# A change to a kernel

A Trainium2 kernel in raw Bass. Each change is traced through the code before it is run; then its result is given, and at the end why.

## The inputs

From the reference program:

~~~python
D_MODEL = 1024
BATCH = 1
SEQ = 256
DEPTH = 2
DEC_BATCH = 8
DEC_SEQ = 1
PAST_LEN = 2048
PAGE_SIZE = 128
D_CONV = D_MODEL // 2
CONV_W = 3
RET_HEADS = 4
RET_DK = 128
RET_DV = 128
D_RET = RET_HEADS * RET_DK
RET_CHUNK = 128
ROPE_BASE = 10000.0
D_FF = 3584
N_EXPERTS = 8
TOP_K = 2
D_EXPERT = 3584
D_PLE = 256
EPS = 1e-6
N_IN = 3 * D_CONV + 4 * D_RET + 2 * D_MODEL
N_DENSE = (DEPTH + 1) // 2
N_MOE = DEPTH // 2
kernel_name = "hybrid_conv_retention_moe_decoder_step"
_drawn_inputs = setup_inputs
def setup_inputs(seed: int = 0) -> dict:
    key = jax.random.key(seed)
    ks = jax.random.split(key, 32)
    f32 = jnp.float32
    nrm = lambda k, shape, scale: jax.random.normal(k, shape, f32) * scale
    gain = lambda k, shape: 1.0 + 0.02 * jax.random.normal(k, shape, f32)
    return {
        "x_prompt": nrm(ks[0], (BATCH, SEQ, D_MODEL), 1.0),
        "x_sample": nrm(ks[1], (DEC_BATCH, DEC_SEQ, D_MODEL), 1.0),
        "state_conv": nrm(ks[2], (DEPTH, DEC_BATCH, CONV_W - 1, D_CONV), 1.0),
        "state_ret": nrm(ks[3], (DEPTH, DEC_BATCH, RET_HEADS, RET_DK, RET_DV), 0.1),
        "p_prompt": nrm(ks[4], (DEPTH, BATCH, SEQ, D_PLE), 1.0),
        "p_sample": nrm(ks[5], (DEPTH, DEC_BATCH, DEC_SEQ, D_PLE), 1.0),
        "norm_mix_g": gain(ks[6], (DEPTH, D_MODEL)),
        "w_in": nrm(ks[7], (DEPTH, D_MODEL, N_IN), D_MODEL ** -0.5),
        "conv_w": nrm(ks[8], (DEPTH, CONV_W, D_CONV), CONV_W ** -0.5),
        "w_conv_out": nrm(ks[9], (DEPTH, D_CONV, D_MODEL), D_CONV ** -0.5),
        "w_ret_out": nrm(ks[10], (DEPTH, RET_HEADS * RET_DV, D_MODEL), (RET_HEADS * RET_DV) ** -0.5),
        "w_o": nrm(ks[11], (DEPTH, D_MODEL, D_MODEL), D_MODEL ** -0.5),
        "norm_ffn_g": gain(ks[12], (DEPTH, D_MODEL)),
        "w_dense_gu": nrm(ks[13], (N_DENSE, D_MODEL, 2 * D_FF), D_MODEL ** -0.5),
        "w_dense_down": nrm(ks[14], (N_DENSE, D_FF, D_MODEL), D_FF ** -0.5),
        "w_router": nrm(ks[15], (N_MOE, D_MODEL, N_EXPERTS), D_MODEL ** -0.5),
        "w_exp_gu": nrm(ks[16], (N_MOE, N_EXPERTS, D_MODEL, 2 * D_EXPERT), D_MODEL ** -0.5),
        "w_exp_down": nrm(ks[17], (N_MOE, N_EXPERTS, D_EXPERT, D_MODEL), D_EXPERT ** -0.5),
        "norm_ple_g": gain(ks[18], (DEPTH, D_MODEL)),
        "w_ple": nrm(ks[19], (DEPTH, D_PLE, D_MODEL), D_PLE ** -0.5),
        "w_ple_gate": nrm(ks[20], (DEPTH, D_MODEL, D_MODEL), D_MODEL ** -0.5),
        "norm_final_g": gain(ks[21], (D_MODEL,)),
    }
def setup_inputs(seed=0):
    import zlib
    import numpy as np
    out = dict(_drawn_inputs(seed))
    spreads = {}
    factors = {'norm_ple_g': 5.186, 'norm_final_g': 2.73}
    for name, (base, spread) in spreads.items():
        noise = np.random.default_rng([zlib.crc32(name.encode()), seed]).standard_normal(out[name].shape)
        drawn = base * np.exp(spread * noise) if base else spread * noise
        out[name] = __import__('jax').numpy.asarray(drawn.astype(out[name].dtype))
    for name, factor in factors.items():
        out[name] = (out[name] * factor).astype(out[name].dtype)
    return out
~~~

## The kernel

This version passes the check below. Parts that the changes do not touch are left out, as marked.

~~~python
import numpy as np
import concourse.bass as bass
from concourse import mybir
from contextlib import ExitStack
D = 1024
SEQ = 256
NB = 8
T = SEQ + NB
KT = D // 128
DC = 512
NH = 4
DK = 128
DR = NH * DK
# ... lines 14 to 17 left out
EPS = 1e-6
PAST = 2048
TT = 88
CH = 2048
RAW, CAST = 6, 3
AHEAD = 2
RING = 3
LINE = 0
C_ID, C_ONE, C_CENT = 0, 128, 256
C_COS, C_SIN = 384, 384 + T
C_DEC = C_SIN + T
C_KD = C_DEC + NH * SEQ
C_EYE24 = C_KD + NH * 2
# ... lines 31 to 37 left out
GAMMA = [1.0 - 2.0 ** (-5.0 - h) for h in range(NH)]
def constants():
# ... lines 40 to 42 left out
    c[:, C_CENT:C_CENT + 128] = np.eye(128) - 1.0 / DK
    half = DK // 2
    inv = (10000.0 ** (-np.arange(half) / half)).astype(np.float32)
    pos = np.concatenate([np.arange(SEQ), np.full(NB, PAST)]).astype(np.float32)
# ... lines 47 to 52 left out
    l = np.arange(SEQ)[None, :]
    s = DK ** -0.5
    for h in range(NH):
        lg = float(np.log(np.float32(GAMMA[h])))
        d = np.where(l >= m, np.exp(np.maximum(l - m, 0) * lg), 0.0) * s
        c[:, C_DEC + h * SEQ:C_DEC + (h + 1) * SEQ] = d
        for i in range(2):
            c[:, C_KD + 2 * h + i] = np.exp((SEQ - 1 - 128 * i - m[:, 0]) * lg) * s
# ... lines 61 to 99 left out
GAIN = {0: 0, 3: 8, 1: 16, 4: 24, 2: 32, 5: 40, 6: 48}
CONVW = 56
def program(nc, A, O):
# ... lines 103 to 106 left out
    with es:
        def sb(name, shape, dt=F32):
            return es.enter_context(nc.sbuf_tensor(name, shape, dt))
        def sem(name):
            return es.enter_context(nc.semaphore(name))
# ... lines 112 to 127 left out
        ub = sb("ub", [128, 4, 2 + SEQ])
        us = sb("us", [128, 4, NB])
# ... lines 130 to 137 left out
        scr = nc.alloc_sbuf_tensor_at("scr", [128, 20 * T], F32, offset=fr_at + 8 * T * 4)
# ... lines 139 to 143 left out
        PS = es.enter_context(nc.psum_tensor("PS", [128, 8, 512], F32))
        ident = con[:, C_ID:C_ID + 128]
        ones = con[:, C_ONE:C_ONE + 128]
        centre = con[:, C_CENT:C_CENT + 128]
        cos = con[:, C_COS:C_COS + T]
        sin = con[:, C_SIN:C_SIN + T]
        dec = con[:, C_DEC:C_DEC + NH * SEQ].rearrange("p (h l) -> p h l", h=NH)
# ... lines 151 to 165 left out
        def pg_tile(l, j):
            return pgt[:, j, :] if l == 0 else zt[:, 8 + j, :]
        xtok = z[:, 0:3 * D].rearrange("p (t f) -> p t f", t=3)
        praw = scr[:, 0:4 * T].rearrange("p (k t) -> p k t", k=4)
        CBt, CCt, CHt = zt[:, 0:4, :], zt[:, 4:8, :], zt[:, 8:12, :]
        Qt, Kt, Vt, Gt = zt[:, 12:16, :], zt[:, 16:20, :], zt[:, 20:24, :], zt[:, 24:28, :]
        rtmp = scr[:, 0:4 * T].rearrange("p (h t) -> p h t", h=4)
        ktok, vtok = scr[:, 0:256], scr[:, 256:512]
        sc = scr[:, 512:896]
        vd = fr[0:24, 8 * T + 896:8 * T + 1920].rearrange("p (b e) -> p b e", b=8)
        kraw = scr[0:24, 896:1024]
        kst = fr[0:24, 8 * T + 1920:8 * T + 2048]
        kst128 = fr[:, 8 * T + 1920:8 * T + 2048]
        vd128 = fr[:, 8 * T + 896:8 * T + 1920].rearrange("p (b e) -> p b e", b=8)
# ... lines 180 to 186 stand in the diff
        PG_BANK = (0, 1, 2, 4, 5, 6, 1, 2)
        PW1 = TB[1]["pw"]
        PW_BANK = ((PW1 - 3) % RING, (PW1 - 2) % RING)
        TOKL_BANK = (5, 6, (PW1 - 1) % RING)
        TOKENS = [(t, h) for h in range(2) for t in range(3)]
        def pw_bank(p):
            return PW_BANK[(p - PW1) % 2] if PW1 <= p < PW1 + 8 else p % RING
# ... lines 194 to 200 stand in the diff
        actT_h, actT_l = fr[:, act_at:act_at + 512], fr[:, act_at + 512:act_at + 1024]
        z_skip = (LINE - z_at) % 512 // 4
        gx = z[:, 3072 + z_skip:3072 + z_skip + D]
        hsum = scr[0:TT, 960:960 + 3 * D].rearrange("p (t f) -> p t f", t=3)
        NROW = 3 * TT + 128
        hrow = nc.dram_tensor("normed_rows", (3 * TT, D), F32, kind="Internal").ap()
        yrow = nc.dram_tensor("expert_rows", (NROW, D), F32, kind="Internal").ap()
        ys = z[:, 4096 + z_skip:4096 + z_skip + D]
        gh, gl = xh[:, 64:64 + D], xl[:, 0:D]
        yh, yl = xh[:, 64 + D:64 + 2 * D], xl[:, D:2 * D]
        sel = ph[0:TT, 0:2, :].rearrange("p a t -> p (a t)")[:, 0:384].rearrange("p (i s) -> p i s", i=3)
        selT = pl[:, 0, :]
        sgm, aam = z[:, z_skip:z_skip + 512], z[:, z_skip + 512:z_skip + 1024]
        rt = z[0:TT, 1600:2200]
# ... lines 215 to 233 left out
        pool_chain, dve_chain = sem("pool_chain"), sem("dve_chain")
        sq_ready, stat_ready, root_ready, rstd_ready = (sem("sq_ready"), sem("stat_ready"),
                                                        sem("root_ready"), sem("rstd_ready"))
        u_ready, y_conv, a32, a_hi, a_lo = (sem("u_ready"), sem("y_conv"), sem("a32"), sem("a_hi"),
                                            sem("a_lo"))
        cbt_ready, cout_sent = sem("cbt_ready"), sem("cout_sent")
        rope_ready, bank3_ready, vT_ready, ktok_ready, vtok_ready = (
            sem("rope_ready"), sem("bank3_ready"), sem("vT_ready"), sem("ktok_ready"), sem("vtok_ready"))
        score_ready, sc_ready, so_ready, so_sent = (
            sem("score_ready"), sem("sc_ready"), sem("so_ready"), sem("so_sent"))
        kv_outer, s_new = sem("kv_outer"), sem("s_new")
        s_in = [sem("s_in0"), sem("s_in1")]
        s_sent = [sem("s_sent0"), sem("s_sent1")]
# ... lines 247 to 254 stand in the diff
        psig = sem("psig")
        wr_hi, wr_lo = sem("wr_hi"), sem("wr_lo")
        tokh_ready, tokl_ready, tokh_done, tokl_done = (sem("tokh_ready"), sem("tokl_ready"),
                                                        sem("tokh_done"), sem("tokl_done"))
        logit_ready, route_act, route_dve, rank_ready, routed = (
            sem("logit_ready"), sem("route_act"), sem("route_dve"), sem("rank_ready"), sem("routed"))
        sel_ready, gath_ready, gx_left, gx_right = (sem("sel_ready"), sem("gath_ready"), sem("gx_left"),
                                                    sem("gx_right"))
        gT_ready, gh_done, gl_done = sem("gT_ready"), sem("gh_done"), sem("gl_done")
        zero_done, yrow_out, sidx_done, ys_done, ys_sent = (sem("zero_done"), sem("yrow_out"), sem("sidx_done"),
                                                                   sem("ys_done"), sem("ys_sent"))
        gone_done, row_done = sem("gone_done"), sem("row_done")
        acc_in, accT_ready, acc_added = sem("acc_in"), sem("accT_ready"), sem("acc_added")
# ... lines 268 to 283 left out
        epsb = sb("epsb", [128, 1])
# ... lines 285 to 291 left out
        scrt = scr[:, :].rearrange("p (t c) -> p t c", c=T)
# ... lines 293 to 447 left out
        def _(pool):
            n_chain = [0]
            def link(ins):
                n_chain[0] += 1
                ins.then_inc(pool_chain, 1)
                pool.wait_ge(pool_chain, n_chain[0])
            def squares(norm):
                tiles = KT
                for j in range(tiles):
                    pool.wait_ge(*x_at(norm, j))
                    if j == 0:
                        pool.wait_ge(stat_ready, turn_of(norm))
                        link(pool.tensor_tensor(sacc[:, :], x[:, 0, :], x[:, 0, :], ALU.mult))
                    else:
                        link(pool.tensor_tensor(sq[:, :], x[:, j, :], x[:, j, :], ALU.mult))
# ... lines 463 to 466 left out
                        else:
                            link(ins)
            def sums(norm):
                tiles = {0: 4, 6: 6}.get(norm, KT)
                for j in range(1, tiles):
# ... lines 472 to 479 left out
                    else:
                        link(ins)
# ... lines 482 to 485 left out
            for l in range(DEPTH):
# ... lines 487 to 502 left out
                pool.tensor_tensor(ub[:, :, 2:2 + SEQ], CCt[:, :, 0:SEQ], CHt[:, :, 0:SEQ], ALU.mult).then_inc(u_ready, 1)
                pool.tensor_tensor(us[:, :, :], CCt[:, :, SEQ:T], CHt[:, :, SEQ:T], ALU.mult).then_inc(u_ready, 1)
# ... lines 505 to 509 left out
                pool.tensor_copy(cbt[:, :, 0:2], ub[:, :, SEQ:SEQ + 2]).then_inc(pad_done, 1)
# ... lines 511 to 518 left out
                pool.tensor_copy(sq[:, 96:192].rearrange("p (h c b) -> p h c b", h=NH, c=3),
                                 Vt[:, :, SEQ:T].unsqueeze(2).to_broadcast([128, NH, 3, NB])).then_inc(kv_rows, 1)
# ... lines 521 to 523 left out
                for h in range(NH):
# ... lines 525 to 527 left out
                    if h + 2 < NH:
# ... lines 529 to 531 left out
                pool.wait_ge(oc_ready, l + 1)
                pool.tensor_tensor(rtmp, Qt, Qt, ALU.mult).then_inc(osq_ready, 1)
                pool.wait_ge(gsilu_ready, l + 1)
                pool.tensor_tensor(Qt, Qt, Gt, ALU.mult).then_inc(og_ready, 1)
# ... lines 536 to 545 left out
            for c in range(4):
                pool.dma_start(yrow.rearrange("(p a) f -> p a f", p=98)[:, :, 256 * c:256 * c + 256],
                               sq[0:98, 0:256].unsqueeze(1).to_broadcast([98, 4, 256])).then_inc(yrow_out, 16)
# ... lines 549 to 586 left out
        def dense_act(act, cast, root, split_x):
# ... lines 588 to 594 left out
            def hi(q, pos, turns=0):
                act.wait_ge(f_act, 1 + q + 3 * turns)
                dst = frt[:, ds(turns * 6 + 2 * pos, 2), :]
                nc.scalar.activation(dst, ffn_tiles(q)[2], ACT.Copy).then_inc(f_hi, 1)
# ... lines 599 to 619 left out
        def ple_act(act, cast, root, split_x, square, l, turns=0):
# ... lines 621 to 626 left out
            def final_tile(j):
                act.wait_ge(*x_at(6, j))
                nc.scalar.activation(xg_tile(j), x[:, j, :], ACT.Copy,
                                     scale=vec[:, GAIN[6] + j:GAIN[6] + j + 1]).then_inc(xg_done, 1)
# ... lines 631 to 664 left out
        def moe_act(act, cast, root, split_x, square, take_pw):
            b = CB[1]["ffn"]
            def token(n):
                tile, h = TOKENS[n]
                act.wait_ge(tokh_ready, n + 1)
                nc.scalar.activation(htok_h[:, tile, 512 * h:512 * h + 512],
                                     PS[0:TT, 3 + n % 2, :], ACT.Copy).then_inc(tokh_done, 1)
# ... lines 672 to 680 left out
            nc.scalar.activation(rt[:, 0:3], PS[0:TT, 7, 24:27], ACT.Abs_reciprocal_sqrt, bias=epsb[0:TT, :],
                                 scale=1.0 / D).then_inc(route_act, 1)
# ... lines 683 to 686 left out
            nc.scalar.activation(htok_l[:, tile, 512 * h:512 * h + 512],
                                 PS[0:TT, TOKL_BANK[2], :], ACT.Copy).then_inc(tokx_done, 1)
# ... lines 689 to 694 left out
            def gathered():
                act.wait_ge(gath_ready, 1)
                nc.scalar.activation(gx[:, 0:512], PS[:, 5, :], ACT.Copy).then_inc(gx_left, 1)
            def turned(it):
                for i in range(2):
                    act.wait_ge(gT_ready, it * 2 + i + 1)
                    nc.scalar.activation(gh[:, 512 * i:512 * i + 512], PS[:, 5 + i, :], ACT.Copy).then_inc(gh_done, 1)
            def gate(m):
                act.wait_ge(g_ready, m + 1)
                nc.scalar.activation(sgm, PS[:, 2, :], ACT.Silu, scale=srs[:, 0:1]).then_inc(sg_done, 1)
            def hi(m):
                act.wait_ge(aT_ready, m + 1)
                nc.scalar.activation(actT_h, PS[:, 4, :], ACT.Copy).then_inc(aTh_done, 1)
            def hi_half(m, i):
                act.wait_ge(aT_ready, m + 1)
                cols = slice(256 * i, 256 * i + 256)
                nc.scalar.activation(actT_h[:, cols], PS[:, 4, cols], ACT.Copy).then_inc(aTh_done, 1)
            def row_outputs(it):
                act.wait_ge(y_ready, it + 1)
                after(act, ys_sent, it * 16)
                for i in range(2):
                    nc.scalar.activation(ys[:, 512 * i:512 * i + 512], PS[:, i, :], ACT.Copy,
                                         scale=sgate[:, 0:1]).then_inc(ys_done, 1)
# ... lines 718 to 747 left out
            nc.scalar.activation(rt[0:1, 232:233], epsb[0:1, :], ACT.Silu)
# ... lines 749 to 766 left out
            for i in range(2):
                act.wait_ge(*((y_ready, last + 1) if i else (y_left, 1)))
                nc.scalar.activation(yh[:, 512 * i:512 * i + 512], PS[:, i, :], ACT.Copy,
                                     scale=sgate[:, 0:1]).then_inc(yh_done, 1)
# ... lines 771 to 778 left out
        def slot_chunk(b, s):
            return (b["conv"] if s < 2 else b["gate"] - 2) + s
# ... lines 781 to 783 left out
        def _(act):
            def cast(c, turns=0):
                act.wait_ge(raw_landed[c % RAW], 16 * (c // RAW + 1) + 16 * turns)
                if not (isinstance(turns, int) and c + RAW * turns < CAST):
                    act.wait_ge(chunk_begun, RAW * turns + c - CAST + 2)
                nc.scalar.activation(whi[:, c % CAST, :], raw[:, c % RAW, :], ACT.Copy).then_inc(hi_done, 1)
            def split_x(norm, tiles=range(KT)):
                for j in tiles:
                    act.wait_ge(*x_at(norm, j))
                    nc.scalar.activation((ph2t if norm == 2 else xht)[:, j, :], x[:, j, :], ACT.Copy,
                                         scale=vec[:, GAIN[norm] + j:GAIN[norm] + j + 1]).then_inc(xh_ready, 1)
# ... lines 795 to 797 left out
            def root(norm):
# ... lines 799 to 802 left out
                nc.scalar.activation(sq_root[:, :], PS[:, 3, 0:T], ACT.Abs_reciprocal_sqrt, bias=epsb[:, :],
                                     scale=1.0 / D).then_inc(root_ready, 1)
            act.dma_start(small[:, :], A["small_tiles"]).then_inc(in_small, 16)
            act.wait_ge(eps_done, 1)
            nc.scalar.activation(sgate[:, :], epsb[:, :], ACT.Copy).then_inc(xh_ready, 1)
# ... lines 808 to 810 left out
            for c, landed in enumerate((raw_half, raw_half2)):
                act.wait_ge(landed, 16)
                nc.scalar.activation(whi[:, c, 0:1024], raw[:, c, 0:1024], ACT.Copy).then_inc(half_hi, 1)
            split_x(0, range(4, 8))
            for c in range(2):
                act.wait_ge(raw_landed[c], 16)
                nc.scalar.activation(whi[:, c, 1024:CH], raw[:, c, 1024:CH], ACT.Copy).then_inc(hi_done, 1)
# ... lines 818 to 820 left out
            nc.scalar.activation(idr[:, :], ident, ACT.Copy).then_inc(idr_done, 1)
            for l in range(DEPTH):
# ... lines 823 to 828 left out
                for i in range(1, 14):
                    if l > 0 or i > 1:
                        cast(b["in"] + i + AHEAD)
                    if l == 0 and i == 5:
                        act.wait_ge(in_p, 16)
                        nc.scalar.activation(ph[:, :, :], praw, ACT.Copy).then_inc(p_hi, 1)
                act.wait_ge(a32, l + 1)
                nc.scalar.activation(fr[:, 0:4 * T], CHt, ACT.Copy).then_inc(a_hi, 1)
                act.wait_ge(rope_ready, 2 * l + 2)
                nc.scalar.activation(sq[:, 0:96].rearrange("p (h c b) -> p h c b", h=NH, c=3),
                                     Kt[:, :, SEQ:T].unsqueeze(2).to_broadcast([128, NH, 3, NB]),
                                     ACT.Copy).then_inc(k_rows, 1)
# ... lines 841 to 847 left out
                for s in range(SLOTS):
                    if s < NH:
                        h = s
                        act.wait_ge(bank3_ready, 6 * l + s + 1)
                        for i in range(2):
                            nc.scalar.activation(ktok[:, 128 * i:128 * i + 128], PS[:, 3, 128 * i:128 * i + 128], ACT.Copy,
                                                 scale=kd[:, 2 * h + i:2 * h + i + 1]).then_inc(ktok_ready, 1)
                        if s == 0:
                            act.wait_ge(kv_zero, l + 1)
                        nc.scalar.activation(kst, PS[0:24, 3, 256:384], ACT.Copy, scale=m1).then_inc(ktok_ready, 1)
                        nc.scalar.activation(kraw, PS[0:24, 3, 256:384], ACT.Copy).then_inc(kraw_ready, 1)
                    if 2 <= s < NH + 2:
                        act.wait_ge(bank3_ready, 6 * l + s + 1)
                        nc.scalar.activation(Qt[:, s - 2, SEQ:T], PS[:, 3, 384:384 + NB], ACT.Copy).then_inc(os_taken, 1)
                    if 1 <= s < NH + 1:
                        act.wait_ge(o_ready, 4 * l + s)
                        nc.scalar.activation(so[:, s - 1, :], PS[:, 5, 384:512], ACT.Copy).then_inc(so_ready, 1)
# ... lines 865 to 874 stand in the diff
                        act.wait_ge(tile_taken, t["conv"])
                    if s < 2:
                        for j in range(4 * s, 4 * s + 4):
                            p = t["conv"] + j
                            act.wait_ge(tile_ready, p + 1)
                            nc.scalar.activation(zt[:, j, :], PS[:, p % RING, 0:T], ACT.Copy).then_inc(tile_taken, 1)
                    if s > 2:
                        sigmoids(s - 1)
                    if s == 4:
                        nc.scalar.activation(Gt, Gt, ACT.Silu).then_inc(gsilu_ready, 1)
                    if s == 8:
                        act.wait_ge(r32, l + 1)
                        nc.scalar.activation(fr[:, 0:4 * T], Qt, ACT.Copy).then_inc(r_hi, 1)
                sigmoids(9)
# ... lines 889 to 891 left out
                def m_round(j):
                    act.wait_ge(m32, 8 * l + j + 1)
                    nc.scalar.activation(frt[:, 8 + j, :], zt[:, j, :], ACT.Copy).then_inc(m_hi, 1)
                def take_pw(j):
                    p = t["pw"] + j
                    act.wait_ge(tile_ready, p + 1)
                    nc.scalar.activation(zt[:, 20 + j, :], PS[:, pw_bank(p), 0:T], ACT.Copy).then_inc(tile_taken, 1)
# ... lines 899 to 902 left out
                for i in range(4):
                    cast(b["o"] + i + AHEAD)
                    if l == 1 and i == 0:
                        act.wait_ge(vtok_ready, 16)
                        nc.scalar.activation(wrh[:, :], wrr[:, :], ACT.Copy).then_inc(wr_hi, 1)
# ... lines 908 to 922 left out
            nc.scalar.activation(frs[:, 0, :], PS[:, 1, 0:3], ACT.Abs_reciprocal_sqrt, bias=epsb[:, :],
                                 scale=1.0 / D).then_inc(root_ready, 1)
            act.wait_ge(frs_ready, 1)
            for i in range(3):
                act.wait_ge(finT_ready, 1)
                nc.scalar.activation(xtok[:, i, 0:512], PS[:, FIN_BANK[i][0], :], ACT.Copy,
                                     scale=frs[:, 1, i:i + 1]).then_inc(out_left, 1)
            act.wait_ge(out_left, 3)
            act.wait_ge(out_right, 3)
            act.dma_start(O["y_sample"][:, 0, :], xtok[128 - NB:128, 2, :]).then_inc(out_sent, 16)
# ... lines 933 to 976 left out
        def ple_dve(dve, v, cast, recip, take, split_x, l, turns=0):
# ... lines 978 to 1022 left out
        def moe_dve(dve, v, cast, recip, take, split_x, link, n_chain, newton):
# ... lines 1024 to 1055 left out
            link(v.tensor_copy(idf[:, :, :], idx[:, :, :]))
            for i in range(2):
                ins = v.tensor_tensor(eq[:, i], iota8.unsqueeze(1).to_broadcast([TT, 3, 8]),
                                      idf[:, :, i:i + 1].to_broadcast([TT, 3, 8]), ALU.is_equal)
# ... lines 1060 to 1067 left out
            link(v.tensor_scalar(posm[:, :, 0:NE], PS[0:TT, 7, 32:56].rearrange("p (t e) -> p t e", t=3),
                                 10000.0, None, ALU.add))
            link(v.tensor_tensor(posm[:, :, 0:NE], posm[:, :, 0:NE], mask, ALU.mult))
            link(v.tensor_scalar(posm[:, :, 0:NE], posm[:, :, 0:NE], -10000.0, None, ALU.add))
# ... lines 1072 to 1079 left out
            link(v.tensor_scalar(rt[:, 232:235], PS[0:TT, 7, 24:27], 1.0 / D, EPS, ALU.mult, ALU.add))
            newton(rg[:, :, 0], rt[:, 232:235], rt[:, 0:3])
            link(v.tensor_tensor(dif, top[:, :, 0:2], top[:, :, 0:1].to_broadcast([TT, 3, 2]), ALU.subtract))
            v.tensor_tensor(dif, dif, rg[:, :, 0:1].to_broadcast([TT, 3, 2]), ALU.mult).then_inc(route_dve, 1)
            link(v.max(cnt[:, 0:8], PS[0:1, 7, 64:72]))
            link(v.tensor_scalar(cnt[:, 8:9], cnt[:, 0:1], 128.5, 1.0, ALU.is_gt, ALU.add))
            link(v.scalar_tensor_tensor(cnt[:, 9:10], cnt[:, 0:1], 256.5, cnt[:, 8:9], ALU.is_gt, ALU.add))
# ... lines 1087 to 1098 left out
            link(v.tensor_tensor(den, ex[:, :, 0], ex[:, :, 1], ALU.add))
            link(v.reciprocal(rden, den))
            link(v.tensor_tensor(gt, ex, rden.unsqueeze(2).to_broadcast([TT, 3, 2]), ALU.mult))
            for i in range(2):
                v.tensor_tensor(gm[:, i], eq[:, i], gt[:, :, i:i + 1].to_broadcast([TT, 3, 8]), ALU.mult).then_inc(dve_chain, 1)
# ... lines 1104 to 1241 left out
        def _(dve):
            v = nc.vector
            n_chain = [0]
            def link(ins):
                n_chain[0] += 1
                ins.then_inc(dve_chain, 1)
                dve.wait_ge(dve_chain, n_chain[0])
            def cast(c, turns=0):
                dve.wait_ge(hi_done, RAW * turns + c + 1)
                v.tensor_tensor(wlo[:, c % CAST, :], raw[:, c % RAW, :],
                                whi[:, c % CAST, :].bitcast(F32), ALU.subtract).then_inc(lo_done, 1)
# ... lines 1253 to 1260 left out
            def newton(y, ms, y0, last=None):
                link(v.tensor_tensor(ms, ms, y0, ALU.mult))
                link(v.scalar_tensor_tensor(ms, ms, -0.5, y0, ALU.mult, ALU.mult))
                if last is None:
                    link(v.scalar_tensor_tensor(y, ms, 1.5, y0, ALU.add, ALU.mult))
                else:
                    v.scalar_tensor_tensor(y, ms, 1.5, y0, ALU.add, ALU.mult).then_inc(last, 1)
            def recip(norm):
                k = turn_of(norm)
                dve.wait_ge(root_ready, k + 1)
                v.tensor_scalar(nwt[:, :], PS[:, 3, 0:T], 1.0 / D, EPS, ALU.mult, ALU.add).then_inc(ms_ready, 1)
                dve.wait_ge(ms_ready, k + 1)
                newton(rstd[:, :], nwt[:, :], sq_root[:, :], rstd_ready)
# ... lines 1274 to 1278 left out
            v.memset(epsb[:, :], EPS).then_inc(eps_done, 1)
# ... lines 1280 to 1307 left out
            for l in range(DEPTH):
# ... lines 1309 to 1322 left out
                def rope(X, half, n):
                    def tab(a, lo):
                        return a[lo:lo + 64, :].unsqueeze(1).to_broadcast([64, 4, T])
                    if half == 0:
                        v.tensor_tensor(rtmp[0:64], X[64:128], tab(sin, 64), ALU.mult).then_inc(dve_chain, 1)
                        n_chain[0] += 1
                        link(v.tensor_tensor(rtmp[64:128], X[0:64], tab(sin, 0), ALU.mult))
                    else:
                        link(v.tensor_tensor(X, X, cos.unsqueeze(1).to_broadcast([128, 4, T]), ALU.mult))
                        v.tensor_tensor(X, X, rtmp, ALU.add).then_inc(rope_ready, 1)
                        dve.wait_ge(rope_ready, n)
                old = cst[:, l, :, :].rearrange("p k (b w) -> p k b w", w=2)
                def conv(tap):
                    for j in range(4):
                        w = vec[:, CONVW + 12 * l + 4 * tap + j:CONVW + 12 * l + 4 * tap + j + 1]
                        yp, ys = CCt[:, j, 0:SEQ], CCt[:, j, SEQ:T]
                        if tap == 2:
                            v.tensor_scalar(yp, ub[:, j, 2:2 + SEQ], w, None, ALU.mult).then_inc(dve_chain, 1)
                            ins = v.tensor_scalar(ys, us[:, j, :], w, None, ALU.mult)
                        else:
                            v.scalar_tensor_tensor(yp, ub[:, j, tap:tap + SEQ], w, yp, ALU.mult, ALU.add).then_inc(dve_chain, 1)
# ... lines 1344 to 1347 left out
                for i in range(13):
# ... lines 1349 to 1355 left out
                    elif i in (9, 10):
                        if l == 0 and i == 9:
                            dve.wait_ge(in_con, 16)
                        rope(Qt, i - 9, 2 * l + 1)
# ... lines 1360 to 1368 left out
                    for n in (2 * s - 4, 2 * s - 3):
                        dve.wait_ge(gsig, 16 * l + n + 1)
                        v.tensor_tensor(zt[:, n, :], zt[:, n, :], gate_tile(n), ALU.mult).then_inc(a_gated, 1)
                for s in range(SLOTS):
                    if 1 <= s < NH + 1:
                        r = 4 * l + s - 1
                        def state(hf):
                            dve.wait_ge(kv_outer, 2 * r + hf + 1)
                            S = St[r % 2][:, 512 * hf:512 * hf + 512]
                            v.scalar_tensor_tensor(S, S, float(np.float32(GAMMA[s - 1])), PS[:, 7, :],
                                                   ALU.mult, ALU.add).then_inc(s_new, 1)
                        dve.wait_ge(s_in[r % 2], 16 * (r // 2 + 1))
                        state(0)
                    if s < NH:
# ... lines 1383 to 1388 stand in the diff
                        dve.wait_ge(vst_ready, 8 * l + 2 * s + 1)
                        v.scalar_tensor_tensor(vst, PS[0:24, 6, 256:384], float(DK ** -0.5), vst.bitcast(F32),
                                               ALU.mult, ALU.subtract).then_inc(vst_ready, 1)
                        dve.wait_ge(vst_ready, 8 * l + 2 * s + 2)
# ... lines 1393 to 1414 stand in the diff
                        dve.wait_ge(a32, l + 1)
                    if s == 9:
                        dve.wait_ge(r32, l + 1)
                        dve.wait_ge(r_hi, l + 1)
                        v.tensor_tensor(fr[:, 4 * T:8 * T].rearrange("p (k t) -> p k t", k=4), Qt,
                                        frt[:, 0:4, :].bitcast(F32), ALU.subtract).then_inc(r_lo, 1)
                    if s == 2:
                        dve.wait_ge(tile_taken, t["gate"])
                    if s >= 2:
                        for n in (2 * s - 4, 2 * s - 3):
                            take(t["gate"] + n, gate_tile(n), rstd[:, :])
                def m_rest(j):
                    dve.wait_ge(m_hi, 8 * l + j + 1)
                    v.tensor_tensor(frt[:, 16 + j, :], zt[:, j, :], frt[:, 8 + j, :].bitcast(F32),
# ... lines 1429 to 1465 left out
                else:
                    moe_dve(dve, v, cast, recip, take, split_x, link, n_chain, newton)
            dve.wait_ge(root_ready, 6)
            link(v.tensor_scalar(frs[:, 2, :], PS[:, 1, 0:3], 1.0 / D, EPS, ALU.mult, ALU.add))
            newton(frs[:, 1, :], frs[:, 2, :], frs[:, 0, :], frs_ready)
# ... lines 1471 to 1486 left out
        def moe_pe(pe, ready, three, tiles_hi, tile_lo, stat):
            mm = nc.tensor.matmul
# ... lines 1489 to 1500 left out
            def token(src, bank, n):
                tile, h = TOKENS[n]
                for k in range(4):
                    ins = mm(PS[0:TT, bank, 128 * k:128 * k + 128],
# ... lines 1505 to 1538 left out
            for i in range(3):
                ins = mm(PS[0:TT, 7, 24 + i:25 + i], sacc[:, TT * i:TT * i + TT], ones[:, 0:1], start=True, stop=True)
# ... lines 1541 to 1550 left out
            for i in range(3):
                for j in range(i + 1):
                    mm(PS[0:TT, 7, 32 + 8 * i:40 + 8 * i], tri if j == i else con[0:TT, C_ONE:C_ONE + TT],
                       mask[:, j, :], start=j == 0, stop=j == i)
            for j in range(3):
                ins = mm(PS[0:TT, 7, 64:72], con[0:TT, C_ONE:C_ONE + TT], mask[:, j, :], start=j == 0, stop=j == 2)
# ... lines 1557 to 1559 left out
            def gather():
                pe.wait_ge(sel_ready, 3)
                for h in range(2):
                    for n, tok in enumerate((htok_h, htok_l)):
                        for i in range(3):
                            ins = mm(PS[:, 5 + h, :], sel[:, i, :], tok[:, i, 512 * h:512 * h + 512],
                                     start=n == 0 and i == 0, stop=n == 1 and i == 2)
                    ins.then_inc(gath_ready, 1)
            def turn_operands(it):
                for h, done in enumerate((gx_left, gx_right)):
# ... lines 1570 to 1573 left out
                    for k in range(4):
                        ins = nc.tensor.transpose(PS[:, 5 + h, 128 * k:128 * k + 128],
                                                  gx[:, 512 * h + 128 * k:512 * h + 128 * k + 128], ident)
                    ins.then_inc(gT_ready, 1)
            def up(c, s, bank, turns, done=None):
                ready(c + s, turns)
                for k in range(4):
# ... lines 1581 to 1583 left out
                    ins = mm(PS[:, bank, :], gh[:, 128 * kk:128 * kk + 128], wh, start=kk == 0, stop=False)
                    if k == 0:
                        ins.then_inc(chunk_begun, 1)
                    mm(PS[:, bank, :], gh[:, 128 * kk:128 * kk + 128], wl, start=False, stop=False)
                    ins = mm(PS[:, bank, :], gl[:, 128 * kk:128 * kk + 128], wh, start=False, stop=kk == 7)
                if s == 1:
                    ins.then_inc(done, 1)
            def down_chunk(c, turns, s, first, last, halves=False):
# ... lines 1592 to 1595 left out
                for n, (k, h) in enumerate(order):
# ... lines 1597 to 1601 left out
                    ins = mm(PS[:, h, :], ah, wh, start=first and kk == 0, stop=False)
                    if n == 0:
                        ins.then_inc(chunk_begun, 1)
                    mm(PS[:, h, :], ah, wl, start=False, stop=False)
                    ins = mm(PS[:, h, :], al, wh, start=False, stop=last and kk == 3)
# ... lines 1607 to 1613 left out
            def turn(m):
                pe.wait_ge(aa_done, m + 1)
                for k in range(4):
                    ins = nc.tensor.transpose(PS[:, 4, 128 * k:128 * k + 128], aam[:, 128 * k:128 * k + 128], ident)
# ... lines 1618 to 1627 left out
            def scatter(tiles):
                for j in tiles:
# ... lines 1630 to 1632 left out
                    mm(out, yh[:, 128 * j:128 * j + 128], selT, start=True, stop=False)
                    mm(out, yl[:, 128 * j:128 * j + 128], selT, start=False, stop=True).then_inc(scat_ready, 1)
            def table(it):
                for i in range(3):
                    ins = mm(PS[:, 7, 0:2 + ITEMS], sel[:, i, :].bitcast(F32), rg[:, i, :], start=i == 0, stop=i == 2)
                ins.then_inc(table_ready, 1)
            def turn_sel(it):
                pe.wait_ge(slot_gate, it + 1)
                for i in range(3):
                    ins = mm(PS[:, 7, 128 + TT * i:128 + TT * i + TT], sel[:, i, :], idr[0:TT, 0:TT], start=True, stop=True)
# ... lines 1643 to 1759 left out
        def _(pe):
            mm = nc.tensor.matmul
# ... lines 1762 to 1770 left out
            def three(out, wh, wl, ah, al, first, last, begins=False):
                ins = mm(out, wh, ah, start=first, stop=False)
                if begins:
                    ins.then_inc(chunk_begun, 1)
                mm(out, wh, al, start=False, stop=False)
                return mm(out, wl, ah, start=False, stop=last)
# ... lines 1777 to 1830 left out
            def tiles_hi(c, p, ks, ns, begins=True):
                for k in ks:
                    for n in ns:
                        at = 256 * k + 128 * n
                        wh = whi[:, c % CAST, at:at + 128]
                        ins = mm(PS[:, in_bank(p + n), 0:T], wh, xht[:, k, :], start=k == 0, stop=False)
                        if begins and k == 0 and n == 0:
                            ins.then_inc(chunk_begun, 1)
                        mm(PS[:, in_bank(p + n), 0:T], wh, xlt[:, k, :], start=False, stop=False)
            def tile_lo(c, p, n, begins=False):
                for k in range(KT):
                    at = 256 * k + 128 * n
                    ins = mm(PS[:, in_bank(p + n), 0:T], wlo[:, c % CAST, at:at + 128], xht[:, k, :],
# ... lines 1844 to 1847 left out
            def first_in():
# ... lines 1849 to 1851 left out
                def high(c, hf):
                    for x_part, done in ((xht, xh_ready), (xlt, xl_ready)):
                        for k in range(4 * hf, 4 * hf + 4):
# ... lines 1855 to 1858 left out
                            for n in range(2):
                                at = 256 * k + 128 * n
                                ins = mm(PS[:, in_bank(p + 2 * c + n), 0:T], whi[:, c, at:at + 128], x_part[:, k, :],
# ... lines 1862 to 1864 left out
                def low(c, hf):
                    for n in range(2):
                        for k in range(4 * hf, 4 * hf + 4):
                            at = 256 * k + 128 * n
                            ins = mm(PS[:, in_bank(p + 2 * c + n), 0:T], wlo[:, c, at:at + 128], xht[:, k, :],
# ... lines 1870 to 1884 left out
                mm(PS[:, 3, 0:T], ones, sacc[:, :], start=True, stop=False)
                mm(PS[:, 3, 0:T], ones, nwt[:, :], start=False, stop=True).then_inc(stat_ready, 1)
# ... lines 1887 to 1900 left out
            def stat(norm):
# ... lines 1902 to 1904 left out
                mm(PS[:, 3, 0:T], ones, sacc[:, :], start=True, stop=True).then_inc(stat_ready, 1)
            pe.wait_ge(warm_ready, 1)
            for i in range(6):
                ins = mm(PS[:, 7, 0:T], sq[:, 0:128], sq[:, :], start=True, stop=True)
            ins.then_inc(tile_ready, 1)
            for l in range(DEPTH):
# ... lines 1911 to 1925 left out
                for s in range(SLOTS):
                    if s > 0 and s <= NH:
                        h, r = s - 1, 4 * l + s - 1
                        pe.wait_ge(ktok_ready, 3 * r + 3)
                        pe.wait_ge(kst_ready, r + 1)
                        pe.wait_ge(vtok_ready, 2 * r + 2)
                        if r > 0:
                            pe.wait_ge(s_new, 2 * r)
                            pe.wait_ge(o_taken, r)
                        def outer(hf):
                            mm(PS[:, 7, :].rearrange("p (b e) -> p b e", b=4), kst128, vd128[:, 4 * hf:4 * hf + 4, :],
                               start=True, stop=True).then_inc(kv_outer, 1)
                        outer(0)
                        for i in range(2):
# ... lines 1940 to 1947 stand in the diff
                    if s < NH + 2:
                        if s > 2:
                            pe.wait_ge(os_taken, 4 * l + s - 2)
                        if s < NH:
                            for i in range(2):
                                nc.tensor.transpose(PS[:, 3, 128 * i:128 * i + 128], Kt[:, s, 128 * i:128 * i + 128], ident)
                            ins = nc.tensor.transpose(PS[0:24, 3, 256:384], sq[:, 24 * s:24 * s + 24], ident)
                        if s >= 2:
                            r = 4 * l + s - 2
                            pe.wait_ge(s_new, 2 * r + 2)
                            for i in range(NB):
                                ins = mm(PS[:, 3, 384 + i:385 + i], St[r % 2][:, 128 * i:128 * i + 128],
                                         Qt[:, s - 2, SEQ + i:SEQ + i + 1], start=True, stop=True)
                        ins.then_inc(bank3_ready, 1)
                    if s < NH:
                        for i in range(2):
                            nc.tensor.transpose(PS[:, 6, 128 * i:128 * i + 128], Vt[:, s, 128 * i:128 * i + 128], ident)
                        nc.tensor.transpose(PS[0:24, 6, 256:384], sq[:, 96 + 24 * s:120 + 24 * s], ident).then_inc(vT_ready, 1)
                        mm(PS[:, 4, 0:256], Kt[:, s, 0:128], Qt[:, s, 0:256], start=True, stop=True)
                        mm(PS[:, 4, 256:384], Kt[:, s, 128:256], Qt[:, s, 128:256], start=True, stop=True).then_inc(score_ready, 1)
# ... lines 1968 to 1988 stand in the diff
                        chunk(b["conv"] + s, t["conv"] + 4 * s, 4, 4, frt[:, 0:4, :], frt[:, 4:8, :])
                    else:
                        chunk(b["gate"] + s - 2, t["gate"] + 2 * s - 4, 8, 2, xht, xlt)
                pe.wait_ge(r_lo, l + 1)
                for i in range(2):
                    chunk(b["ret"] + i, t["ret"] + 4 * i, 4, 4, frt[:, 0:4, :], frt[:, 4:8, :])
                chunk_late(b["o"], t["o"], (m_lo, [8 * l + k + 1 for k in range(8)]), None, frt[:, 8:16, :], frt[:, 16:24, :])
                for i in range(1, 4):
                    chunk(b["o"] + i, t["o"] + 2 * i, 8, 2, frt[:, 8:16, :], frt[:, 16:24, :])
                if l == 0:
                    for hf in range(2):
                        c0, t0 = b["ffn"] + 22 * hf, t[f"gu{hf}"]
                        if hf == 0:
                            chunk(c0, t0, 8, 2, xht, xlt, each=x_split(8), norm=1, at_tile=1, at_k=2)
# ... lines 2003 to 2016 left out
            def final(k):
# ... lines 2018 to 2020 left out
                for i, at in enumerate(FIN_AT):
                    ins = nc.tensor.transpose(PS[:, FIN_BANK[i][k // 4], 128 * (k % 4):128 * (k % 4) + 128],
                                              xg_tile(k)[:, at:at + 128], ident)
# ... lines 2024 to 2030 left out
            for i, at in enumerate(FIN_AT):
                for n, part in enumerate((nwt, sq_tile(6, 7))):
                    ins = mm(PS[:, 1, i:i + 1], part[:, at:at + 128], ones[:, 0:1], start=n == 0, stop=n == 1)
# ... lines 2034 to 2036 left out
_OUTS = [("y_prompt", (1, SEQ, D)), ("y_sample", (NB, 1, D)), ("conv_tiles", (DEPTH, 128, 4, 18)),
         ("ret_tiles", (DEPTH, 128, NH, DK)), ("state_tiles", (DEPTH, NH, 128, NB * DK))]
def tiles_of(rows):
    return np.ascontiguousarray(np.swapaxes(rows, -1, -2).reshape(*rows.shape[:-2], -1, 128, rows.shape[-2]))
def laid_out(inputs):
# ... lines 2042 to 2048 left out
    convs = tiles_of(np.asarray(inputs["state_conv"]).reshape(DEPTH, 2 * NB, DC)).transpose(2, 0, 1, 3).reshape(128, -1)
# ... lines 2050 to 2052 left out
    given["state_tiles"] = np.ascontiguousarray(state.reshape(DEPTH, NH, DK, NB * DK))
    given["constants"] = constants()
    return given
def kernel(**inputs):
# ... lines 2057 to 2070 left out
    conv_sample = conv[..., 2:].reshape(DEPTH, 128, 4, NB, 2).transpose(0, 3, 4, 2, 1).reshape(DEPTH, NB, CW - 1, DC)
    ret_prompt = out["ret_tiles"].reshape(DEPTH, DK, NH, DK).transpose(0, 2, 1, 3).reshape(DEPTH, 1, NH, DK, DK)
    ret_sample = out["state_tiles"].reshape(DEPTH, NH, DK, NB, DK).transpose(0, 3, 1, 2, 4)
    return tuple(np.ascontiguousarray(a) for a in (out["y_prompt"], out["y_sample"], conv_prompt, ret_prompt,
                                                   conv_sample, ret_sample))
~~~

## The check

Each version is built for the chip and then run in the instruction-level simulator with its race detector on. The run must end, and the outputs must be finite and agree with the reference within bounds. A version can fail by a data race, a semaphore race, a deadlock, NaN or inf, wrong values, a read of memory that it has not written, or a refusal by the build. The simulator fills memory that was never written with NaN and refuses most reads of bytes that still belong to an earlier tile. The race detector takes semaphore waits and drains, with what follows from them, as order. Queue order serves between TensorE's matmuls and transposes, except in the row-tile case below; on another engine it does not order a compute instruction's write after an earlier compute instruction's read, whatever the distance. It also counts as data races, when nothing orders them, two engines on one PSUM bank and 32-partition quadrant, reads included; two matmuls from different row tiles of one tiling mode into one bank and quadrant; and two Pool instructions in which different Q7 cores both read or both write the same 16 partitions, the cores being counted from each operand's start partition. A wait on an engine's compute instruction covers its earlier compute instructions. Most reads of SBUF or PSUM bytes last written under another tensor's name are refused, padding included.

## Change 1, to the kernel above

~~~diff
--- before.py
+++ after.py
@@ -180,7 +180,9 @@
         kv128 = fr[:, 8 * T + 896:8 * T + 2048]
         St = [scr[:, 2112 + 1024 * i:3136 + 1024 * i] for i in range(2)]
         so = scr[:, 4160:4672].rearrange("p (h e) -> p h e", h=4)
-        diag = scr[0:TT, 1056:2112].rearrange("p (n c) -> p n c", c=TT)
+        rinv = scr[:, 4 * T:8 * T].rearrange("p (h t) -> p h t", h=4)
+        vcen = scr[:, 4672:4928].rearrange("p (i e) -> p i e", i=2)
+        vsum = scr[:, 4928:4930]
         FIN_AT = (0, 128, T - 128)
         FIN_BANK = ((3, 4), (5, 6), (7, 0))
         LAST_BANK = (5, 6, 2, 3, 4, 5, 6, 2)
@@ -194,7 +196,6 @@
         def bank_of(p):
             j = p - TB[1]["pg"]
             return PG_BANK[j] if 0 <= j < 8 else p % RING
-        gstat = scr[0:TT, 5184:5208].rearrange("p (a n) -> p a n", a=2)
         htok_h = fr[0:TT, 0:3072].rearrange("p (t f) -> p t f", t=3)
         htok_l = fr[0:TT, 3072:6144].rearrange("p (t f) -> p t f", t=3)
         act_at = 6144 + (LINE - (fr_at + 4 * 6144)) % 512 // 4
@@ -247,8 +248,8 @@
         o_ready, o_taken, os_taken, cent_ready, oc_ready, osq_ready, og_ready = (
             sem("o_ready"), sem("o_taken"), sem("os_taken"), sem("cent_ready"), sem("oc_ready"),
             sem("osq_ready"), sem("og_ready"))
-        var_ready, groot_ready, diag_ready, rsb_ready = (
-            sem("var_ready"), sem("groot_ready"), sem("diag_ready"), sem("rsb_ready"))
+        vsum_ready, vcen_ready = sem("vsum_ready"), sem("vcen_ready")
+        var_ready, groot_ready = sem("var_ready"), sem("groot_ready")
         gsilu_ready, r32, r_hi, r_lo = sem("gsilu_ready"), sem("r32"), sem("r_hi"), sem("r_lo")
         gsig, a_gated, m32, m_hi, m_lo = sem("gsig"), sem("a_gated"), sem("m32"), sem("m_hi"), sem("m_lo")
         f_silu, f_act, f_hi, f_lo = sem("f_silu"), sem("f_act"), sem("f_hi"), sem("f_lo")
@@ -865,10 +866,13 @@
                         nc.scalar.activation(Qt[:, s - 1, 0:SEQ], PS[:, 5, 0:SEQ], ACT.Copy).then_inc(o_taken, 1)
                     if s == 6:
                         act.wait_ge(cent_ready, l + 1)
-                        nc.scalar.activation(Qt, PS[:, 4:8, 0:T], ACT.Copy).then_inc(oc_ready, 1)
+                        nc.scalar.activation(Qt[:, :, SEQ:T], PS[:, 4, 0:NH * NB].rearrange("p (h b) -> p h b", h=NH),
+                                             ACT.Copy).then_inc(oc_ready, 1)
                     if s == 7:
                         act.wait_ge(var_ready, l + 1)
-                        nc.scalar.activation(gstat[:, 1, :], PS[0:TT, 3, 0:12], ACT.Abs_reciprocal_sqrt, bias=epsb[0:TT, :],
+                        nc.scalar.activation(rinv, PS[:, 4:8, 0:T], ACT.Abs_reciprocal_sqrt, bias=epsb[:, :],
+                                             scale=1.0 / DK).then_inc(groot_ready, 1)
+                        nc.scalar.activation(rtmp, PS[:, 4:8, 0:T], ACT.Identity, bias=epsb[:, :],
                                              scale=1.0 / DK).then_inc(groot_ready, 1)
                     cast(slot_chunk(b, s) + AHEAD)
                     if s == 0:
@@ -1383,6 +1387,9 @@
                         dve.wait_ge(vT_ready, 4 * l + s + 1)
                         v.tensor_copy(vtok, PS[:, 6, 0:256]).then_inc(vtok_ready, 1)
                         v.tensor_scalar(vst, PS[0:24, 6, 256:384], m2, None, ALU.mult).then_inc(vst_ready, 1)
+                        dve.wait_ge(vtok_ready, 8 * l + 2 * s + 1)
+                        v.tensor_reduce(vsum, vtok.rearrange("p (i e) -> p i e", i=2), mybir.AxisListType.X,
+                                        ALU.add).then_inc(vsum_ready, 1)
                         dve.wait_ge(ktok_ready, 12 * l + 3 * s + 3)
                         dve.wait_ge(kraw_ready, 4 * l + s + 1)
                         v.tensor_tensor(kst, kraw, kst.bitcast(F32), ALU.subtract).then_inc(kst_ready, 1)
@@ -1393,22 +1400,24 @@
                         dve.wait_ge(kst_ready, 4 * l + s + 1)
                         v.tensor_tensor(vd, vst.bitcast(F32).unsqueeze(1).to_broadcast([24, 8, 128]),
                                         eye24.unsqueeze(2).to_broadcast([24, 8, 128]), ALU.mult).then_inc(vtok_ready, 1)
+                        dve.wait_ge(vsum_ready, 4 * l + s + 1)
+                        v.scalar_tensor_tensor(vcen, vsum.unsqueeze(2).to_broadcast([128, 2, 128]), -1.0 / DK,
+                                               vtok.rearrange("p (i e) -> p i e", i=2), ALU.mult,
+                                               ALU.add).then_inc(vcen_ready, 1)
                         dve.wait_ge(score_ready, 4 * l + s + 1)
                         v.tensor_tensor(sc[:, 0:256], PS[:, 4, 0:256], dec[:, s, :], ALU.mult).then_inc(sc_ready, 1)
                         v.tensor_tensor(sc[:, 256:384], PS[:, 4, 256:384], dec[:, s, 0:128], ALU.mult).then_inc(sc_ready, 1)
                     if 1 <= s < NH + 1:
                         state(1)
+                    if s == 8:
+                        link(v.scalar_tensor_tensor(rtmp, rtmp, -0.5, rinv, ALU.mult, ALU.mult))
+                        link(v.scalar_tensor_tensor(rinv, rtmp, 1.5, rinv, ALU.add, ALU.mult))
+                        dve.wait_ge(og_ready, l + 1)
+                        v.tensor_tensor(Qt, Qt, rinv, ALU.mult).then_inc(r32, 1)
+                    cast(slot_chunk(b, s) + AHEAD)
                     if s == 7:
-                        dve.wait_ge(groot_ready, l + 1)
-                        link(v.tensor_scalar(gstat[:, 0, :], PS[0:TT, 3, 0:12], 1.0 / DK, EPS, ALU.mult, ALU.add))
-                        newton(gstat[:, 1, :], gstat[:, 0, :], gstat[:, 1, :])
-                        v.tensor_tensor(diag, ident[0:TT, 0:TT].unsqueeze(1).to_broadcast([TT, 12, TT]),
-                                        gstat[:, 1, :].unsqueeze(2).to_broadcast([TT, 12, TT]), ALU.mult).then_inc(diag_ready, 1)
-                    if s == 8:
-                        dve.wait_ge(rsb_ready, l + 1)
-                        dve.wait_ge(og_ready, l + 1)
-                        v.tensor_tensor(Qt, Qt, PS[:, 4:8, 0:T], ALU.mult).then_inc(r32, 1)
-                    cast(slot_chunk(b, s) + AHEAD)
+                        dve.wait_ge(groot_ready, 2 * l + 2)
+                        link(v.tensor_tensor(rtmp, rtmp, rinv, ALU.mult))
                     if 3 <= s < 7:
                         gated(s - 1)
                     if s == 0:
@@ -1940,8 +1949,9 @@
                             mm(PS[:, 5, 384:512], ktok[:, 128 * i:128 * i + 128], vtok[:, 128 * i:128 * i + 128],
                                start=i == 0, stop=i == 1)
                         pe.wait_ge(sc_ready, 2 * r + 2)
-                        mm(PS[:, 5, 0:256], vtok[:, 0:128], sc[:, 0:256], start=True, stop=False, skip_group_check=True)
-                        mm(PS[:, 5, 128:256], vtok[:, 128:256], sc[:, 256:384], start=False, stop=True,
+                        pe.wait_ge(vcen_ready, r + 1)
+                        mm(PS[:, 5, 0:256], vcen[:, 0, :], sc[:, 0:256], start=True, stop=False, skip_group_check=True)
+                        mm(PS[:, 5, 128:256], vcen[:, 1, :], sc[:, 256:384], start=False, stop=True,
                            skip_group_check=True).then_inc(o_ready, 1)
                         pe.wait_ge(s_new, 2 * r + 1)
                         outer(1)
@@ -1968,21 +1978,13 @@
                     if s == 6:
                         pe.wait_ge(os_taken, 4 * l + 4)
                         pe.wait_ge(o_taken, 4 * l + 4)
-                        for h in range(NH):
-                            ins = mm(PS[:, 4 + h, 0:T], centre, Qt[:, h, :], start=True, stop=True)
-                        ins.then_inc(cent_ready, 1)
+                        mm(PS[:, 4, 0:NH * NB].rearrange("p (h b) -> p h b", h=NH), centre, Qt[:, :, SEQ:T],
+                           start=True, stop=True).then_inc(cent_ready, 1)
                     if s == 7:
                         pe.wait_ge(osq_ready, l + 1)
                         for h in range(NH):
-                            for i in range(3):
-                                ins = mm(PS[0:TT, 3, 3 * h + i:3 * h + i + 1], rtmp[:, h, TT * i:TT * i + TT],
-                                         ones[:, 0:1], start=True, stop=True)
+                            ins = mm(PS[:, 4 + h, 0:T], ones, rtmp[:, h, :], start=True, stop=True)
                         ins.then_inc(var_ready, 1)
-                    if s == 8:
-                        pe.wait_ge(diag_ready, l + 1)
-                        for h in range(NH):
-                            ins = mm(PS[:, 4 + h, 0:T], ones[0:TT, :], diag[:, 3 * h:3 * h + 3, :], start=True, stop=True)
-                        ins.then_inc(rsb_ready, 1)
                     if s < 2:
                         if s == 0:
                             pe.wait_ge(a_lo, l + 1)
~~~

### Trace

1. Hunks in order.
 - Views: `diag` (scr 1056:2112) goes. `rinv` (scr 1056:2112, 128 partitions), `vcen` (4672:4928) and `vsum` (4928:4930) come. `gstat` goes.
 - Semaphores: `diag_ready` and `rsb_ready` go; `vsum_ready` and `vcen_ready` come.
 - ACT s==6 copies only 32 sample columns, from bank 4. ACT s==7 writes `rinv` and `rtmp` from banks 4 to 7, adding two to `groot_ready`.
 - DVE slots 0 to 3 add a reduce into `vsum` and a `vcen` operation. The Newton step is spread over s==7 and s==8.
 - PE's output matmuls read `vcen`. s==6 centres N=32 into bank 4. s==7 sums squares with `ones` into banks 4 to 7. The s==8 block goes.

2. Algebra. Does centring V equal centring the output? The matmul gives out[e,l] = sum over tokens of v[token,e]*sc[token,l], linear in e. `vcen` = vsum*(-1/128) + vtok, with the mean taken over e in each token row. That equals applying `centre` to the output. The state matmul into PS[:,5,384:512] still reads raw `vtok`, and the sample path uses uncentred V through `vst` and `vd`. Sample outputs come from `St`, so they still need `centre` and get it at s==6. The value is right.

3. Shapes. `vtok` is scr 256:512, seen as [128,2,128]; reducing X gives [128,2], and `vsum.unsqueeze(2)` broadcasts back. The centre output is 4*8=32 columns of bank 4 and its rhs is [128,4,8]. Each variance matmul has N=264, at most 512, so it stays in one bank. All SBUF operands are fp32. `vcen` has one SBUF broadcast input and one SBUF tensor input, both starting at partition 0, so the quadrant warning on the Trainium skill's VectorE page is not met.

4. Counts. For l=0, s=0 the `vtok` copy makes `vtok_ready` 1, and the wait is 1. For s=3 the previous six plus one give 7, and the wait is 0+6+1=7. For l=1, s=3 it is 8+6+1=15. The second increment, by `vd`, is issued later by the same engine. `vsum_ready` and `vcen_ready` rise once a head; PE at slot s uses r=4l+s-1 and waits for r+1, which is head s-1. For l=1, s=4: r=7, wait 8, the eighth head. `groot_ready` rises by two a layer, and the wait 2l+2 gives 2 then 4.

5. Reuse of `vtok`, `vsum` and `vcen`. Does anything order DVE's next writes after earlier reads? At slot s+1 PE waits for `vcen_ready`, runs the output matmuls, then the transposes that raise `vT_ready`. DVE waits for that `vT_ready` before it rewrites `vtok`. The chain covers PE's reads of `vcen` and DVE's own reads of `vsum` and `vtok`. The same-engine write after read is therefore ordered by semaphores.

6. Bytes under `vcen`. `St` ends at 2112+2048=4160, `so` at 4672, and scr at 20*264=5280. `vsum` ends at 4930, inside. Because scr sits at `fr_at + 8*T*4`, frt tiles 8 to 23 are scr 0:4224, below `vcen`. The placement of `gate_tile` is on a line left out.

7. `rinv` aliases `vd128` and `kst128` (fr columns 8T+896 to 8T+2048), which PE's `outer` reads. ACT writes `rinv` after `var_ready`, a PE instruction issued after all `outer` matmuls, so their reads are complete. All 1056 columns are written under the scr name before DVE reads them. The write now dirties all 128 partitions where `diag` touched 88. Layer 1 uses `kv_zero` before `kst`; its memset is left out, but `kv128` names all 128 partitions.

8. PSUM banks. PE s==6 writes bank 4: the last DVE score reads are covered by `sc_ready` 2r+2 in slot 4. PE s==7 writes banks 4 to 7. Bank 4 was read by ACT's copy; `oc_ready`, then Pool's `osq_ready`, then PE's wait close it. Bank 5 is closed by `o_taken` 4l+4, bank 6 by `vtok_ready`, and bank 7 by the slot 5 wait for `s_new` 2r+2. ACT's two reads follow `var_ready`. Later PE work follows `r_lo`, which descends from `groot_ready` through `r32`. The conv, gate and ret chunks use banks 0 to 2.

9. `Qt` and `rtmp`. ACT's sample copy into `Qt` follows `cent_ready`, so PE has read it. The prompt columns were already copied by ACT before `o_taken`, and Pool's wait for `oc_ready` covers ACT's earlier writes. ACT overwrites `rtmp` after `var_ready`, which covers PE's reads, and `osq_ready` covers Pool's write. `Identity` with scale 1/128 and bias eps gives ms.

10. Newton. Slot 7: rtmp = ms*y. Slot 8: rtmp = -0.5*ms*y*y, then rinv = (rtmp+1.5)*y. Each sits in `link`, so reads and in-place writes are separated by `dve_chain`. The last multiply follows `og_ready` and raises `r32` once. `m_round` later writes frt 8 to 15, the same bytes as `rtmp` and `rinv`; ACT has already waited for `r32` at s==8, which covers those DVE reads.

11. Deadlock. DVE slot 7 casts first. That cast needs ACT's slot 7 cast, which follows `var_ready` and then chunk 7 beginning. PE raises `var_ready` before chunk 7, needing only `osq_ready` from Pool, which needs ACT slot 6. `groot_ready` precedes ACT's cast. DVE then takes tiles gate+10 and gate+11. In slot 8 ACT casts before waiting for `r32`, and chunk 8 needs the weights cast in slot 6 and the tiles up to gate+10 taken by DVE. No cycle appears.

12. Builder points. `tensor_reduce` passes axis then op by position; nothing printed shows its signature, and the Trainium skill does not say. fp32 output raises no low-precision question. `gstat` and `diag` have no remaining printed user.

13. Forecast: no fault follows from the printed lines. The riskiest access is ACT's full-width `rinv` write over the `vd128`/`kst128` bytes, closed by `act.wait_ge(var_ready, l + 1)`. The remaining doubt is an unseen user of scr 4672:4930. A pass is expected.

Verdict before the run: it passes the check (chance of passing: 80 in 100).

### Result

The version passed the check. It also gave the right result on a Trainium2 chip.

## Why change 1 passed

A near version failed with a data race:

~~~text
PsumBankConflict: PSUM bank conflict (core 0): Activation READ(PS) and the earlier DVE READ(PS) both use PSUM bank 4, partitions 0-31, and nothing orders them: the earlier instruction is DVE instruction #169 and engine Activation is only synchronized with DVE instructions through #163.
[cut]
~~~

From that version to this one:

~~~diff
--- before.py
+++ after.py
@@ -873,4 +873,6 @@
                         nc.scalar.activation(rinv, PS[:, 4:8, 0:T], ACT.Abs_reciprocal_sqrt, bias=epsb[:, :],
                                              scale=1.0 / DK).then_inc(groot_ready, 1)
+                        nc.scalar.activation(rtmp, PS[:, 4:8, 0:T], ACT.Identity, bias=epsb[:, :],
+                                             scale=1.0 / DK).then_inc(groot_ready, 1)
                     cast(slot_chunk(b, s) + AHEAD)
                     if s == 0:
@@ -1408,13 +1410,13 @@
                     if 1 <= s < NH + 1:
                         state(1)
-                    if s == 7:
-                        dve.wait_ge(var_ready, l + 1)
-                        link(v.tensor_scalar(rtmp, PS[:, 4:8, 0:T], 1.0 / DK, EPS, ALU.mult, ALU.add))
-                        dve.wait_ge(groot_ready, l + 1)
-                        newton(rinv, rtmp, rinv)
                     if s == 8:
+                        link(v.scalar_tensor_tensor(rtmp, rtmp, -0.5, rinv, ALU.mult, ALU.mult))
+                        link(v.scalar_tensor_tensor(rinv, rtmp, 1.5, rinv, ALU.add, ALU.mult))
                         dve.wait_ge(og_ready, l + 1)
                         v.tensor_tensor(Qt, Qt, rinv, ALU.mult).then_inc(r32, 1)
                     cast(slot_chunk(b, s) + AHEAD)
+                    if s == 7:
+                        dve.wait_ge(groot_ready, 2 * l + 2)
+                        link(v.tensor_tensor(rtmp, rtmp, rinv, ALU.mult))
                     if 3 <= s < 7:
                         gated(s - 1)
~~~

The easiest place to break is slot 7, where PE fills banks 4 to 7 with the sums of squares and raises `var_ready`. Two engines may not touch one PSUM bank and quadrant unordered, reads included. The check and message say so, and the Trainium skill's PSUM page measures read against read colliding.

Here ACT alone reads the sums. One activation writes `rinv`, a second with `ACT.Identity`, `bias=epsb[:, :]` and `scale=1.0 / DK` writes the mean square plus eps to `rtmp` in SBUF. DVE's `dve.wait_ge(groot_ready, 2 * l + 2)` covers both activations, and its three Newton operations read only `rtmp` and `rinv`.

The near version had DVE wait for `var_ready` and read `PS[:, 4:8, 0:T]` in `tensor_scalar`, while ACT read the same banks after the same `var_ready`. Neither waited for the other before reading; DVE's `groot_ready` wait came after its read. That fits the message: Activation READ and the earlier DVE READ on bank 4, partitions 0-31. DVE #169 is likely that `tensor_scalar`; the message names no source line.

DVE's earlier bank 4 score reads are ordered through `sc_ready`, PE and `var_ready`. The kernel before the change had DVE wait for `groot_ready` before reading bank 3, and only DVE read the broadcast result in banks 4 to 7.

The trace in hindsight. The forecast was right. Steps 8 and 10 carry the decision: ACT's reads follow `var_ready`, and Newton runs on `rtmp` and `rinv` behind `link`. Step 8 closes DVE's earlier reads of banks 4, 6 and 7, but neither step states that DVE reads none of the new sums beside ACT, which is the risk the near version shows; step 13 instead ranks the `rinv` write over the `vd128` bytes first. Step 4's count of two per layer for `groot_ready` is correct. Step 6 rested on the left-out `gate_tile`, step 7 on the left-out `kv_zero` memset, and step 12 on an unseen signature. The pass settles for the check the argument order of `tensor_reduce`, the zeroing under the right name and the use of scr 4672:4930; the chip's right result is separate evidence.

To carry over. When a change leaves a result in PSUM for both ScalarE and VectorE, check that their reads of each bank and quadrant are ordered with each other, since a shared wait on the TensorE producer does not order two reads.
